# A change to a kernel

A Trainium2 kernel in Tile for eight cores. Each change is traced through the code before it is run; then its result is given, and at the end why.

## The inputs

From the reference program:

~~~python
D_MODEL = 1024
BATCH = 1
SEQ = 512
DEPTH = 1
LRU_WIDTH = D_MODEL // 2
LRU_BLOCKS = 8
LRU_BLOCK = LRU_WIDTH // LRU_BLOCKS
CONV_WIDTH = 4
LRU_C = 8.0
NSA_HEADS = 8
HEAD_DIM = 64
NSA_WIDTH = NSA_HEADS * HEAD_DIM
NSA_KV_HEADS = 2
NSA_GROUP = NSA_HEADS // NSA_KV_HEADS
KV_WIDTH = NSA_KV_HEADS * HEAD_DIM
N_BRANCH = 3
CMP_STRIDE = 16
CMP_BLOCK = 2 * CMP_STRIDE
CMP_HIDDEN = 256
SEL_BLOCK = 64
SEL_TOPK = 16
WINDOW = 512
Q_BLOCK = 128
SEL_Q_CHUNK = 16
MIX_WIDTH = LRU_WIDTH + NSA_WIDTH
IN_SPLITS = (LRU_WIDTH, LRU_WIDTH, NSA_WIDTH, KV_WIDTH, KV_WIDTH, KV_WIDTH, KV_WIDTH, KV_WIDTH, KV_WIDTH, N_BRANCH * NSA_HEADS, NSA_WIDTH)
IN_WIDTH = sum(IN_SPLITS)
ATTN_SCALE = HEAD_DIM ** -0.5
NEG_INF = -1e30
FORCE = 1e6
EPS = 1e-6
kernel_name = 'hymba_rglru_nsa_alibi_adaln_block'
~~~

## The kernel

This version passes the check below. Parts that the changes do not touch are left out, as marked.

~~~python
from concourse import mybir
import concourse.bass as bass
GROUPS = [list(range(8))]
ALL = ("core_a", "core_b", "hbm")
BF = mybir.dt.bfloat16
F32 = mybir.dt.float32
FR = mybir.dt.float32r
OP = mybir.AluOpType
AF = mybir.ActivationFunctionType
AX = mybir.AxisListType
NEG = -1e30
EPS = 1e-6
def input_shard_spec():
    return {
# ... lines 15 to 19 left out
        "b_rg_a": (None, ALL),
        "w_rg_x": (None, ALL, None, None),
        "b_rg_x": (None, ALL),
# ... lines 23 to 25 left out
        "g_out_lru": (None, ALL),
        "g_out_nsa": (None, ALL),
    }
def kernel(tc, ins, outs):
    nc = tc.nc
    out = outs[0]
    V, S, G, PE = nc.vector, nc.scalar, nc.gpsimd, nc.tensor
    def act(o, i, f, bias=None, scale=None, accum=None):
        kw = {}
        if bias is not None:
            kw["bias"] = bias
        if scale is not None:
            kw["scale"] = scale
        if accum is not None:
            kw["accum_out"] = accum
        return S.activation(out=o, in_=i, func=f, **kw)
    def ts(o, i, s1, s2, op0, op1=None):
        if op1 is None:
            return V.tensor_scalar(out=o, in0=i, scalar1=s1, scalar2=None, op0=op0)
        return V.tensor_scalar(out=o, in0=i, scalar1=s1, scalar2=s2, op0=op0, op1=op1)
    def tt(o, a, b, op):
        return V.tensor_tensor(out=o, in0=a, in1=b, op=op)
    def stt(o, a, s, b, op0, op1):
        return V.scalar_tensor_tensor(out=o, in0=a, scalar=s, in1=b, op0=op0, op1=op1)
    def mm(o, l, r, start, stop, skip=False):
        if skip:
            return PE.matmul(out=o, lhsT=l, rhs=r, start=start, stop=stop, skip_group_check=True)
        return PE.matmul(out=o, lhsT=l, rhs=r, start=start, stop=stop)
    with (
        tc.sbuf_pool(name="sb", bufs=1) as sb,
        tc.sbuf_pool(name="wk", bufs=3) as wk,
        tc.psum_pool(name="pt", bufs=2) as pt,
        tc.psum_pool(name="pm", bufs=6) as pm,
    ):
        ALLENG = {mybir.EngineType.SP, mybir.EngineType.Pool, mybir.EngineType.PE, mybir.EngineType.Activation, mybir.EngineType.DVE}
# ... lines 61 to 66 stand in the diff
        xt = sb.tile([128, 4, 1024], BF, name="xt")
        w_cmp = sb.tile([128, 8, 2, 64], BF, name="w_cmp")
        w_l = sb.tile([128, 8, 2, 64], BF, name="w_l")
        w_qk = sb.tile([128, 8, 192], BF, name="w_qk")
        w_vz = sb.tile([128, 8, 216], BF, name="w_vz")
        w1k = sb.tile([128, 16, 64], BF, name="w1k")
        w1v = sb.tile([128, 16, 64], BF, name="w1v")
        w2 = sb.tile([128, 4, 64], BF, name="w2")
        wol = sb.tile([128, 4, 1024], BF, name="wol")
        won = sb.tile([128, 4, 1024], BF, name="won")
        wg = sb.tile([128, 2, 128], BF, name="wg")
        xr = sb.tile([128, 512], BF, name="xr")
# ... lines 79 to 82 left out
        idf = sb.tile([128, 128], F32, name="idf")
        def tpose(o, i, n):
            PE.transpose(o, i, idn[0:n, 0:n])
        def tposef(o, i, n):
            PE.transpose(o, i, idf[0:n, 0:n])
        cau = sb.tile([128, 128], BF, name="cau")
        cmk = sb.tile([128, 4, 31], BF, name="cmk")
        val = sb.tile([128, 4], F32, name="val")
        slp = sb.tile([128, 8], F32, name="slp")
        slc = sb.tile([128, 1], F32, name="slc")
        ones = sb.tile([128, 128], BF, name="ones")
        zer = sb.tile([128, 64], BF, name="zer")
        qkT = sb.tile([65, 3, 512], FR, name="qkT")
        kcT = sb.tile([65, 32], FR, name="kcT")
# ... lines 97 to 99 left out
        epst = sb.tile([128, 1], F32, name="epst")
# ... lines 101 to 105 left out
        modf = mod[:].rearrange("p a b -> p (a b)")
        hT = sb.tile([128, 8, 512], BF, name="hT")
# ... lines 108 to 111 left out
        VN = ["conv_b", "b_rg_a", "b_rg_x", "lru_lambda", "g_q", "g_k_slc", "g_k_win", "g_k_cmp", "g_out_lru"]
        def vload(eng, nm):
            n = 4 + VN.index(nm)
            eng.dma_start(out=vecs[n:n + 1], in_=ins[nm][0].unsqueeze(0).unsqueeze(0).to_broadcast([1, 2, 64]))
        def sumsq(eng, i, lo, hi, o):
            junk = wk.tile([128, 1024], BF, name="junk")
            if eng is S:
                act(junk[:, lo:hi], xt[:, i, lo:hi], AF.Square, accum=o)
            else:
                V.scalar_tensor_tensor(out=junk[:, lo:hi], in0=xt[:, i, lo:hi], scalar=1.0, in1=xt[:, i, lo:hi], op0=OP.mult, op1=OP.mult, accum_out=o)
        def rstd(i, n):
            act(rsx[:, i:i + n], ssx[:, i:i + n], AF.Ln, bias=epst[:], scale=1.0 / 1024)
            act(rsx[:, i:i + n], rsx[:, i:i + n], AF.Exp, scale=-0.5)
        def xdiag(i):
            ts(dgx[:, i, :], idn[:], rsx[:, i:i + 1], None, OP.mult)
# ... lines 127 to 131 left out
        S.preload_act_table_set("natural_log_exp_and_others")
        S.dma_start(out=rows[0:8, :], in_=ins["norm_g"][0].rearrange("(r p) -> r p", p=128))
        S.dma_start(out=rows[8:11, :], in_=ins["b_ada"][0].rearrange("(r p) -> r p", p=128))
# ... lines 135 to 139 left out
            nc.sync.dma_start(out=xt[:, i, :], in_=ins["x"][0, i * 128:(i + 1) * 128, :])
        pdv = nc.vector.partition_id()
        psp = nc.sync.partition_id()
        grp = psp // 4
        for nm in VN[7:]:
            vload(nc.sync, nm)
        for i in range(2):
            nc.sync.dma_start(out=w_cmp[:, :, i, :], in_=wcol(grp * 64 + (1536 + 128 * i)))
        G.memset(idn[:], 0.0)
        G.affine_select(out=idn[:], in_=idn[:], compare_op=OP.not_equal, fill=1.0, base=0, pattern=[[-1, 128]], channel_multiplier=1)
# ... lines 150 to 155 stand in the diff
        G.dma_start(out=vecs[0:4], in_=ins["conv_w"][0].unsqueeze(1).to_broadcast([4, 2, 64]))
        for nm in VN[:7]:
            vload(G, nm)
        G.memset(wg[:], 0.0)
        ts(c1[:], cT[:], -1.0, 80.0, OP.mult, OP.min)
        act(c1[:], c1[:], AF.Exp)
        ts(c1[:], c1[:], 1.0, None, OP.add)
        V.reciprocal(out=c1[:], in_=c1[:])
        tt(c1[:], c1[:], cT[:], OP.mult)
        V.tensor_copy(out=sc[:, :, 0], in_=c1[:])
        tt(sc[:, :, 1], c1[:], sc[:, :, 0], OP.subtract)
        V.tensor_copy(out=idf[:], in_=idn[:])
        V.tensor_copy(out=slc[:], in_=slp[:, bass.ds(pdv, 1)])
        for b in (0, 1):
            ts(qkT[64:65, b, :], al[64:65, :], slc[64:65, :], None, OP.mult)
        ts(kcT[:, 31:32], al[0:65, 0:1], 0.0, None, OP.mult)
        ts(kcT[64:65, 0:31], alc[64:65, :], slc[64:65, :], None, OP.mult)
        with tc.collective(replica_groups=GROUPS, shared_outs=[mod[:]], sems=1) as cc:
            (rs,) = cc.sems
            G.memset(cau[:], 0.0)
            G.affine_select(out=cau[:], in_=cau[:], compare_op=OP.is_ge, fill=NEG, base=0, pattern=[[-1, 128]], channel_multiplier=1)
            G.memset(zer[:], 0.0)
            G.memset(ones[:], 1.0)
            pmod = pt.tile([128, 512], F32, name="tp")
            for k in range(8):
                if k == 4:
                    ptr = pt.tile([128, 1024], BF, name="tp")
                    tpose(ptr[:, 0:11], rows[0:11, :], 11)
                for m in range(3):
                    mm(pmod[:, 2 * m:2 * m + 2], wa[:, k, m * 128:(m + 1) * 128], sc[:, k, :], k == 0 and m == 0, k == 7, True)
# ... lines 186 to 191 stand in the diff
        sumsq(S, 0, 0, 1024, ssx[:, 0:1])
        sumsq(V, 1, 0, 1024, ssx[:, 1:2])
        V.tensor_copy(out=w_l[0:1, 0, 0, 0:1], in_=ssx[0:1, 1:2])
        rstd(0, 1)
        xdiag(0)
        xpose(0)
        sumsq(S, 2, 0, 1024, ssx[:, 2:3])
        sumsq(V, 3, 0, 640, ssx[:, 4:5])
        sumsq(S, 3, 640, 1024, ssx[:, 3:4])
# ... lines 201 to 203 left out
        tt(ssx[:, 3:4], ssx[:, 3:4], ssx[:, 4:5], OP.add)
# ... lines 205 to 216 left out
        for i in range(2):
            nc.sync.dma_start(out=w_vz[:, :, i * 64:(i + 1) * 64], in_=wcol(grp * 64 + (1920 + 256 * i)))
        nc.sync.dma_start(out=w_vz[:, :, 128:192], in_=wcol(psp * 64 + 2328))
        nc.sync.dma_start(out=w_vz[:, :, 192:216], in_=w_in[:, 2304:2328].rearrange("(k p) c -> p k c", p=128))
# ... lines 221 to 223 left out
        G.dma_start(out=posr[0:16, :], in_=ins["cmp_pos_k"][0].rearrange("(a b) d -> a (b d)", b=2))
        G.dma_start(out=posr[16:32, :], in_=ins["cmp_pos_v"][0].rearrange("(a b) d -> a (b d)", b=2))
        G.dma_start(out=gnr[:], in_=ins["g_out_nsa"][0].unsqueeze(0).to_broadcast([128, 64]))
        G.tensor_scalar(out=qkT[64:65, 2, :], in0=al[64:65, :], scalar1=0.0, scalar2=1.0, op0=OP.mult, op1=OP.add)
        G.memset(val[:], 1.0)
        G.affine_select(out=val[:], in_=val[:], compare_op=OP.is_ge, fill=0.0, base=-31, pattern=[[128, 4]], channel_multiplier=1)
        G.memset(cmk[:], 0.0)
        G.affine_select(out=cmk[:], in_=cmk[:], compare_op=OP.is_ge, fill=NEG, base=-31, pattern=[[128, 4], [-16, 31]], channel_multiplier=1)
        stt(s1[:], modf[:, 8:16], 1.0, cr[:, 0:8], OP.add, OP.mult)
        for k in range(8):
            if k % 2 == 0:
                ts(hT[:, k, :], px[k][:], s1[:, k:k + 1], modf[:, k:k + 1], OP.mult, OP.add)
            else:
                act(hT[:, k, :], px[k][:], AF.Identity, bias=modf[:, k:k + 1], scale=s1[:, k:k + 1])
        for h in range(2):
            for d in range(2):
                G.tensor_copy(out=sel[:, h, d, :], in_=idf[:, h * 64:(h + 1) * 64])
        vc_ = sb.tile([128, 16], F32, name="vcols")
        posc = sb.tile([128, 32], BF, name="posc")
        col = {nm: vc_[:, 4 + n:5 + n] for n, nm in enumerate(VN)}
        gqk = sb.tile([64, 3], F32, name="gqk")
        sp8 = sb.tile([128, 1], F32, name="sp8")
        spa = sb.tile([128, 2], F32, name="spa")
        def small_vecs():
            ptv = pt.tile([128, 1024], BF, name="tp")
            tpose(ptv[:, 0:13], vecs[0:13].rearrange("a b c -> a (b c)"), 13)
            V.tensor_copy(out=vc_[:, 0:13], in_=ptv[:, 0:13])
            ts(spa[:, 0:1], col["lru_lambda"], -1.0, 0.0, OP.mult, OP.max)
            stt(spa[:, 1:2], col["lru_lambda"], -1.0, col["lru_lambda"], OP.mult, OP.max)
            act(spa[:, 1:2], spa[:, 1:2], AF.Exp, scale=-1.0)
            act(spa[:, 1:2], spa[:, 1:2], AF.Ln, bias=1.0)
        def small_vecs2():
            ts(gqk[:], vc_[0:64, 9:12], col["g_q"][0:64], 0.125, OP.mult, OP.mult)
            tt(sp8[:], spa[:, 0:1], spa[:, 1:2], OP.add)
            ts(sp8[:], sp8[:], -8.0, None, OP.mult)
        def pos_cols():
            ptv = pt.tile([128, 1024], BF, name="tp")
            tpose(ptv[:, 0:32], posr[:], 32)
            V.tensor_copy(out=posc[:], in_=ptv[:, 0:32])
        vv = sb.tile([128, 4, 2, 64], BF, name="vv")
        zz = sb.tile([128, 4, 88], F32, name="zz")
        pqs, rqs, qns, sqs = {}, {}, {}, {}
        def qk_mm(i):
            pqs[i] = pq = pm.tile([128, 512], F32, name="mm")
            for k in range(8):
                mm(pq[:, 0:192], hT[:, k, i * 128:(i + 1) * 128], w_qk[:, k, :], k == 0, k == 7)
        def pq3(i):
            return pqs[i][:, 0:192].rearrange("p (a b) -> p a b", b=64)
        def qk_sq(i):
            sqs[i] = sq = sb.tile([128, 3, 64], F32, name=f"sq{i}")
            act(sq[:], pq3(i), AF.Square)
        def qk_red(i):
            rqs[i] = rq = sb.tile([128, 3], F32, name=f"rq{i}")
            V.tensor_reduce(out=rq[:], in_=sqs[i][:], axis=AX.X, op=OP.add)
        def qk_rs(i):
            rq = rqs[i]
            act(rq[:], rq[:], AF.Ln, bias=epst[:], scale=1.0 / 64)
            act(rq[:], rq[:], AF.Exp, scale=-0.5)
        def qk_n(i):
            qns[i] = qn = sb.tile([128, 3, 64], F32, name=f"qn{i}")
            tt(qn[:], pq3(i), rqs[i][:].unsqueeze(2).to_broadcast([128, 3, 64]), OP.mult)
        def qk_t(i):
            pqt = pt.tile([128, 512], F32, name="tp")
# ... lines 287 to 292 left out
            pv = pm.tile([128, 512], F32, name="mm")
# ... lines 294 to 297 left out
        keo = sb.tile([128, 2, 256], BF, name="keo")
        pks = [pm.tile([128, 512], F32, name="mm") for _ in range(2)]
        plx = pm.tile([128, 512], F32, name="mm")
# ... lines 301 to 310 left out
        sg = sb.tile([128, 2, 256], F32, name="sg")
        la = sb.tile([128, 256], F32, name="la")
        av = sb.tile([128, 256], F32, name="av")
        om = sb.tile([128, 256], F32, name="om")
        ix = sb.tile([128, 256], F32, name="ix")
        hs = sb.tile([128, 256], F32, name="hs")
        hl = sb.tile([128, 1], F32, name="hl")
        zc = sb.tile([128, 256], F32, name="zc")
        zs = sb.tile([128, 256], F32, name="zs")
        sqh = sb.tile([128, 4, 2, 64], BF, name="sqh")
        ssl = sb.tile([128, 8], F32, name="ssl")
        yl = sb.tile([64, 8, 64], BF, name="yl")
        yla = sb.tile([128, 4, 64], BF, name="yla")
        sla = sb.tile([128, 8], F32, name="sla")
        box = {}
        def conv(j):
            stt(xc[:] if j < 3 else xcb[:], plx[:, j:j + 256], vc_[:, j:j + 1], xc[:], OP.mult, OP.add)
        def lru_gates_mm():
            box["g"] = pg = pm.tile([128, 2, 256], F32, name="mm")
            for t in range(2):
                mm(pg[:, t, :], wg[:, t, :], xcb[:], True, True)
# ... lines 332 to 338 left out
        def lru_z_mm():
            box["z"] = pz = pm.tile([128, 512], F32, name="mm")
# ... lines 341 to 349 left out
        def lru_ss():
            pss = [pm.tile([128, 512], F32, name="mm") for _ in range(2)]
            for hh in range(2):
                hp = hh * 64
# ... lines 354 to 361 left out
        hidE = sb.tile([128, 8, 31], BF, name="hidE")
        def mlp_mm():
            pb = pm.tile([128, 512], F32, name="mm")
# ... lines 365 to 367 left out
            ph = pm.tile([128, 512], F32, name="mm")
# ... lines 369 to 383 left out
        sz = sb.tile([128, 4, 88], F32, name="sz")
        gl = sb.tile([128, 4, 3], F32, name="gl")
        zn = sb.tile([128, 4, 64], F32, name="zn")
# ... lines 387 to 390 left out
        su4 = sb.tile([128, 4, 2], F32, name="su4")
        cf4 = sb.tile([128, 4, 2], F32, name="cf4")
        o4 = sb.tile([128, 4, 64], F32, name="o4")
        yb4 = sb.tile([128, 4, 64], BF, name="yb4")
        ssn4 = sb.tile([128, 4], F32, name="ssn4")
        yn = sb.tile([64, 8, 64], BF, name="yn")
        yna = sb.tile([128, 4, 64], BF, name="yna")
        ssn = sb.tile([128, 8], F32, name="ssn")
        sna = sb.tile([128, 8], F32, name="sna")
        pss_, nms, pes, pts, pTs, pavs = {}, {}, {}, {}, {}, {}
        def a_s(i, b):
            nk = (i + 1) * 128
            pss_[i, b] = ps = pm.tile([128, 512], F32, name="mm")
            mm(ps[:, 0:nk], qkT[:, 2, i * 128:(i + 1) * 128], qkT[:, b, 0:nk], True, False, True)
            mm(ps[:, nk - 128:nk], idn[:], cau[:], False, True, True)
        def a_max(i, b):
            nk = (i + 1) * 128
            nms[i, b] = nm = sb.tile([128, 1], F32, name=f"nm{i}{b}")
            V.tensor_reduce(out=nm[:], in_=pss_[i, b][:, 0:nk], axis=AX.X, op=OP.max, negate=True)
        def a_exp(i, b):
            nk = (i + 1) * 128
            pes[i, b] = pe = sb.tile([128, 512], BF, name=f"pe{i}{b}")
            act(pe[:, 0:nk], pss_[i, b][:, 0:nk], AF.Exp, bias=nms[i, b][:], accum=su4[:, i, b:b + 1])
        def a_t(i, b):
            pts[i, b] = ptt = pt.tile([128, 1024], BF, name="tp")
            for j in range(i + 1):
                tpose(ptt[:, j * 128:(j + 1) * 128], pes[i, b][:, j * 128:(j + 1) * 128], 128)
        def a_cp(i, b, eng):
            nk = (i + 1) * 128
            pTs[i, b] = pT = sb.tile([128, 512], BF, name=f"pT{i}{b}")
            if eng is V:
                V.tensor_copy(out=pT[:, 0:nk], in_=pts[i, b][:, 0:nk])
            else:
                act(pT[:, 0:nk], pts[i, b][:, 0:nk], AF.Copy)
# ... lines 425 to 427 left out
        def a_av(i, b):
            if b == 0:
                pavs[i] = pm.tile([128, 512], F32, name="mm")
# ... lines 431 to 438 left out
        def a_sq(i):
            osq = sb.tile([128, 64], F32, name=f"osq{i}")
            act(osq[:], o4[:, i], AF.Square, accum=ssn4[:, i:i + 1])
        def a_y(i, n):
            tt(yb4[:, i:i + n], o4[:, i:i + n], zn[:, i:i + n], OP.mult)
        def a_yt(i, n, eng):
            pyt = pt.tile([128, 1024], BF, name="tp")
# ... lines 446 to 454 left out
        ksq = sb.tile([31, 64], F32, name="ksq")
        kss = sb.tile([31, 1], F32, name="kss")
        kcn = sb.tile([31, 64], F32, name="kcn")
        cm = sb.tile([128, 4], F32, name="cm")
        ce = sb.tile([128, 4, 31], F32, name="ce")
        cp = sb.tile([128, 4, 31], BF, name="cp")
        cpT = sb.tile([31, 512], BF, name="cpT")
        oc = sb.tile([128, 4, 64], F32, name="oc")
        def c_kv():
            V.tensor_copy(out=hsel[:], in_=hidE[:, bass.ds((pdv // 4) * 4, 4), :])
            box["k"] = pkc = pm.tile([128, 512], F32, name="mm")
            for q in range(4):
                mm(pkc[0:31, 0:64], hsel[0:64, q, :], w2[0:64, q, :], q == 0, q == 3)
            box["v"] = pvc = pm.tile([128, 512], F32, name="mm")
            for q in range(4):
                mm(pvc[0:31, 0:64], hsel[64:128, q, :], w2[64:128, q, :], q == 0, q == 3)
            act(ksq[:], pkc[0:31, 0:64], AF.Square, accum=kss[:])
            act(kss[:], kss[:], AF.Ln, bias=epst[0:31], scale=1.0 / 64)
            act(kss[:], kss[:], AF.Exp, scale=-0.5)
        def c_kn():
            V.tensor_copy(out=vcm[:], in_=box["v"][0:31, 0:64])
            ts(kcn[:], box["k"][0:31, 0:64], kss[:], None, OP.mult)
        def c_kt():
            pct = pt.tile([128, 512], F32, name="tp")
            tposef(pct[0:64, 0:31], kcn[:], 31)
            ts(kcT[0:64, 0:31], pct[0:64, 0:31], gqk[:, 2:3], None, OP.mult)
        def c_s():
            psc = pm.tile([128, 512], F32, name="mm")
            box["s"] = pscv = psc[:, 0:128].rearrange("p (a b) -> p a b", a=4)
            for i in range(4):
                mm(pscv[:, i, :], qkT[:, 2, i * 128:(i + 1) * 128], kcT[:], True, False, True)
                mm(pscv[:, i, 0:31], idn[:], cmk[:, i, :], False, True, True)
        def c_max():
            V.tensor_reduce(out=cm[:], in_=box["s"][:, :, 0:31], axis=AX.X, op=OP.max)
            tt(ce[:], box["s"][:, :, 0:31], cm[:].unsqueeze(2).to_broadcast([128, 4, 31]), OP.subtract)
            act(cp[:], ce[:], AF.Exp)
        def c_t():
            box["t"] = pcp = pt.tile([128, 1024], BF, name="tp")
            for i in range(4):
                tpose(pcp[0:31, i * 128:(i + 1) * 128], cp[:, i, :], 128)
        def c_sum():
            V.tensor_reduce(out=cm[:], in_=cp[:], axis=AX.X, op=OP.add)
            V.reciprocal(out=cm[:], in_=cm[:])
            tt(cm[:], cm[:], val[:], OP.mult)
            tt(cm[:], cm[:], gl[:, :, 0], OP.mult)
        def c_cp():
            act(cpT[:], box["t"][0:31, 0:512], AF.Copy)
        def c_av():
            box["c"] = pcv = pm.tile([128, 512], F32, name="mm")
            for i in range(4):
                mm(pcv[:, i * 64:(i + 1) * 64], cpT[:, i * 128:(i + 1) * 128], vcm[:], i == 0, True, True)
        def c_oc():
            tt(oc[:], box["c"][:, 0:256].rearrange("p (a b) -> p a b", a=4), cm[:].unsqueeze(2).to_broadcast([128, 4, 64]), OP.mult)
        gb = sb.tile([128, 512], F32, name="gb")
        rl = sb.tile([128, 1], F32, name="rl")
        rn = sb.tile([128, 1], F32, name="rn")
        base = sb.tile([128, 512], F32, name="base")
# ... lines 512 to 514 left out
        dgg = sb.tile([128, 8, 128], BF, name="dgg")
        def gate_rows():
            pgb = pm.tile([128, 512], F32, name="mm")
            for k in range(8):
                hp = (k // 4) * 64
                mm(pgb[hp:hp + 64, (k % 4) * 128:(k % 4) * 128 + 128], ones[:, 0:64], dgg[:, k, :], True, True, True)
            act(gb[:], pgb[:], AF.Copy)
        def rowrms(o, src):
            V.tensor_reduce(out=o, in_=src, axis=AX.X, op=OP.add)
            act(o, o, AF.Ln, bias=epst[:], scale=1.0 / 512)
            act(o, o, AF.Exp, scale=-0.5)
        def outproj(y, w):
            p = pm.tile([128, 512], F32, name="mm")
            for r in range(4):
                for hh in range(2):
                    mm(p[hh * 64:hh * 64 + 64, :], y[:, r, :], w[:, r, hh * 512:(hh + 1) * 512], r == 0, r == 3)
            return p
        box2 = {}
        def opencoll(outs_, k):
            box2["cm"] = cmgr = tc.collective(replica_groups=GROUPS, shared_outs=outs_, sems=k)
            box2["cc"] = cmgr.__enter__()
        def uncoll():
            box2["cm"].__exit__(None, None, None)
# ... lines 538 to 540 left out
        for k in range(3):
            lx_mm(k)
        for k in range(3, 8):
            cmp_mm(k)
            lx_mm(k)
        nc.sync.dma_start(out=w2[0:64], in_=ins["cmp_w2_k"][0].rearrange("(q p) c -> p q c", p=64))
        nc.sync.dma_start(out=w2[64:128], in_=ins["cmp_w2_v"][0].rearrange("(q p) c -> p q c", p=64))
        for hh in range(2):
            nc.sync.dma_start(out=xr[hh * 64:hh * 64 + 64, :], in_=ins["x"][0, bass.ds(psp * 64, 64), hh * 512:(hh + 1) * 512])
# ... lines 550 to 640 stand in the diff
        act(av[:], la[:], AF.Exp)
# ... lines 642 to 651 stand in the diff
        n = cc.remote_dma_broadcast_einops(hidE[:], hid[:], remote_sem=cc.sems[0], repeat="R p f -> S p R f")
# ... lines 653 to 832 stand in the diff
        a_y(0, 2)
        a_sq(0)
        a_sq(1)
        pyt01 = pt.tile([128, 1024], BF, name="tp")
        for j in range(2):
            tpose(pyt01[0:64, j * 128:(j + 1) * 128], yb4[:, 0 + j], 128)
        act(yn[:, 0:4, :].rearrange("p a b -> p (a b)"), pyt01[0:64, 0:256], AF.Copy)
        pss = pm.tile([128, 512], F32, name="mm")
        for h in range(2):
            mm(pss[:, h * 4:h * 4 + 4], sel[:, h].rearrange("p a b -> p (a b)"), ssn4[:], h == 0, True, True)
        V.tensor_copy(out=ssn[:].rearrange("p (i h) -> p h i", h=2), in_=pss[:, 0:8].rearrange("p (h i) -> p h i", h=2))
        cc = box2["cc"]
        n1 = cc.remote_dma_broadcast_einops(yna[:], yn[:], remote_sem=cc.sems[0], rearrange="R (p q) S f -> S (R p) q f", sizes={"q": 4})
        n2 = cc.remote_dma_broadcast_einops(sna[:].unsqueeze(2), ssn[:].unsqueeze(2), remote_sem=cc.sems[1], rearrange="R p S f -> S p R f")
        cc.wait_inc(cc.sems[0], n1, acquire=[yna[:]])
        cc.wait_inc(cc.sems[1], n2, acquire=[sna[:]])
        uncoll()
        with tc.collective(replica_groups=GROUPS, shared_outs=[rall[:]], sems=1) as cc:
            (rs,) = cc.sems
            pn = outproj(yna, won)
            rowrms(rn[:], sna[:])
            stt(f1[:], pn[:], rn[:], gb[:], OP.mult, OP.mult)
            tt(res[:], f1[:], base[:], OP.add)
            n = cc.remote_dma_broadcast_einops(rall[:], res[:], remote_sem=rs, repeat="R p f -> S p R f")
# ... lines 857 to 859 left out
        S.dma_start(out=ov[1], in_=rall[64:128])
        manual.__exit__(None, None, None)
~~~

## The check

Each version is built for the chip and then run in the instruction-level simulator with its race detector on. The run must end, and the outputs must be finite and agree with the reference within bounds. A version can fail by a data race, a semaphore race, a deadlock, NaN or inf, wrong values, a read of memory that it has not written, or a refusal by the build. The simulator fills memory that was never written with NaN and refuses most reads of bytes that still belong to an earlier tile. Tile gives a tile its slot at its first write; tiles of one tag take their slots in the order in which the code first writes them, while other ready work may be reordered; a deadlock over slots is found when the kernel is built.

## Change 1, to the kernel above

~~~diff
--- before.py
+++ after.py
@@ -61,6 +61,9 @@
         cT = sb.tile([128, 8], BF, name="cT")
         rows = sb.tile([32, 128], BF, name="rows")
         vecs = sb.tile([32, 2, 64], BF, name="vecs")
+        tA = sb.tile([128, 256], F32, name="tA")
+        tB = sb.tile([128, 256], F32, name="tB")
+        tC = sb.tile([128, 256], F32, name="tC")
         posr = sb.tile([32, 128], BF, name="posr")
         gnr = sb.tile([128, 64], BF, name="gnr")
         wa = sb.tile([128, 8, 384], BF, name="wa")
@@ -150,6 +153,8 @@
         for h in range(8):
             G.memset(slp[:, h:h + 1], 2.0 ** (-(h + 1)))
         G.memset(epst[:], EPS)
+        G.memset(tB[:], 2.0)
+        G.memset(tC[:], 2.0)
         G.memset(al[0:64, 0:1], 0.0)
         G.iota(al[64:65, :], pattern=[[1, 512]], base=-256, channel_multiplier=0, allow_small_or_imprecise_dtypes=True)
         G.iota(alc[64:65, :], pattern=[[16, 31]], base=31 - 256, channel_multiplier=0, allow_small_or_imprecise_dtypes=True)
@@ -186,6 +191,17 @@
             V.tensor_copy(out=cr[:, 0:11], in_=ptr[:, 0:11])
             V.tensor_reduce(out=modm[:], in_=pmod[:, 0:6].rearrange("p (a b) -> p a b", b=2), axis=AX.X, op=OP.add)
             tt(modm[:], modm[:], cr[:, 8:11], OP.add)
+            G.tensor_tensor(out=tA[:, 0:3], in0=tB[:, 0:3], in1=tC[:, 0:3], op=OP.pow)
+            G.tensor_tensor(out=tA[:, 0:31], in0=tB[:, 0:31], in1=tC[:, 0:31], op=OP.pow)
+            G.tensor_tensor(out=tA[:, 0:256], in0=tB[:, 0:256], in1=tC[:, 0:256], op=OP.pow)
+            G.tensor_tensor(out=tA[:, 0:256], in0=tB[:, 0:256], in1=tC[:, 0:256], op=OP.divide)
+            G.tensor_tensor(out=tA[:, 0:3], in0=tB[:, 0:3], in1=tC[:, 0:3], op=OP.divide)
+            G.tensor_tensor(out=tA[:, 0:3], in0=tB[:, 0:3], in1=tC[:, 0:3], op=OP.mult)
+            G.tensor_scalar(out=tA[:, 0:3], in0=tB[:, 0:3], scalar1=1.0, scalar2=3.0, op0=OP.mult, op1=OP.add)
+            G.tensor_scalar(out=tA[:, 0:256], in0=tB[:, 0:256], scalar1=1.0, scalar2=3.0, op0=OP.mult, op1=OP.add)
+            V.tensor_tensor(out=tA[:, 0:256], in0=tB[:, 0:256], in1=tC[:, 0:256], op=OP.divide)
+            V.reciprocal(out=tA[:, 0:256], in_=tB[:, 0:256])
+            V.tensor_tensor(out=tA[:, 0:256], in0=tB[:, 0:256], in1=tC[:, 0:256], op=OP.mult)
             n = cc.remote_dma_broadcast_einops(mod[:], modm[:], remote_sem=rs, repeat="R p f -> S p R f")
             cc.wait_inc(rs, n, acquire=[mod[:]])
         px = [pm.tile([128, 512], F32, name="mm") for _ in range(6)] + [pt.tile([128, 512], F32, name="tp") for _ in range(2)]
@@ -550,91 +566,91 @@
         nc.sync.dma_start(out=wol[:], in_=ins["w_out"][0, 0:512, :].rearrange("(p q) c -> p q c", q=4))
         ptv = pt.tile([128, 1024], BF, name="tp")
         tpose(ptv[:, 0:13], vecs[0:13].rearrange("a b c -> a (b c)"), 13)
+        act(keo[:, 1, :], pks[1][:, 0:256], AF.Copy)
+        opencoll([hidE[:]], 1)
+        qk_mm(2)
         act(keo[:, 0, :], pks[0][:, 0:256], AF.Copy)
-        opencoll([hidE[:]], 1)
-        qk_mm(0)
-        act(keo[:, 1, :], pks[1][:, 0:256], AF.Copy)
         V.tensor_copy(out=vc_[:, 0:13], in_=ptv[:, 0:13])
         stt(spa[:, 1:2], col["lru_lambda"], -1.0, col["lru_lambda"], OP.mult, OP.max)
         ts(spa[:, 0:1], col["lru_lambda"], -1.0, 0.0, OP.mult, OP.max)
         act(xc[:], plx[:, 0:256], AF.Identity, bias=col["conv_b"], scale=vc_[:, 0:1])
         ts(gqk[:], vc_[0:64, 9:12], col["g_q"][0:64], 0.125, OP.mult, OP.mult)
         qk_mm(1)
-        G.tensor_scalar(out=dgg[:, 2, :], in0=idf[:], scalar1=modf[:, 18:19], scalar2=None, op0=OP.mult)
+        G.tensor_scalar(out=dgg[:, 6, :], in0=idf[:], scalar1=modf[:, 22:23], scalar2=None, op0=OP.mult)
         act(spa[:, 1:2], spa[:, 1:2], AF.Exp, scale=-1.0)
         act(spa[:, 1:2], spa[:, 1:2], AF.Ln, bias=1.0)
         conv(1)
-        qk_sq(0)
-        G.tensor_scalar(out=dgg[:, 1, :], in0=idf[:], scalar1=modf[:, 17:18], scalar2=None, op0=OP.mult)
+        qk_sq(2)
+        G.tensor_scalar(out=dgg[:, 5, :], in0=idf[:], scalar1=modf[:, 21:22], scalar2=None, op0=OP.mult)
         ptp = pt.tile([128, 1024], BF, name="tp")
         tpose(ptp[:, 0:32], posr[:], 32)
         conv(2)
-        qk_mm(3)
+        qk_mm(0)
         qk_sq(1)
         V.tensor_copy(out=posc[:], in_=ptp[:, 0:32])
+        G.tensor_scalar(out=dgg[:, 7, :], in0=idf[:], scalar1=modf[:, 23:24], scalar2=None, op0=OP.mult)
+        conv(3)
+        qk_mm(3)
+        tt(sp8[:], spa[:, 0:1], spa[:, 1:2], OP.add)
+        qk_red(1)
+        G.tensor_scalar(out=dgg[:, 2, :], in0=idf[:], scalar1=modf[:, 18:19], scalar2=None, op0=OP.mult)
+        qk_sq(0)
+        ts(sp8[:], sp8[:], -8.0, None, OP.mult)
+        qk_red(2)
+        act(rqs[1][:], rqs[1][:], AF.Ln, bias=epst[:], scale=1.0 / 64)
+        lru_gates_mm()
+        G.tensor_scalar(out=dgg[:, 1, :], in0=idf[:], scalar1=modf[:, 17:18], scalar2=None, op0=OP.mult)
+        qk_red(0)
+        act(rqs[1][:], rqs[1][:], AF.Exp, scale=-0.5)
+        qk_sq(3)
+        pv2 = pm.tile([128, 512], F32, name="mm")
+        for k in range(8):
+            mm(pv2[:, 0:216], hT[:, k, 256:384], w_vz[:, k, :], k == 0, k == 7)
+        ts(sg[:, 0, :], box["g"][:, 0, :], col["b_rg_a"], -40.0, OP.add, OP.max)
+        act(rqs[0][:], rqs[0][:], AF.Ln, bias=epst[:], scale=1.0 / 64)
         G.tensor_scalar(out=dgg[:, 4, :], in0=idf[:], scalar1=modf[:, 20:21], scalar2=None, op0=OP.mult)
-        conv(3)
-        qk_mm(2)
-        tt(sp8[:], spa[:, 0:1], spa[:, 1:2], OP.add)
-        qk_red(0)
-        G.tensor_scalar(out=dgg[:, 5, :], in0=idf[:], scalar1=modf[:, 21:22], scalar2=None, op0=OP.mult)
-        qk_sq(3)
-        ts(sp8[:], sp8[:], -8.0, None, OP.mult)
-        qk_red(1)
-        act(rqs[0][:], rqs[0][:], AF.Ln, bias=epst[:], scale=1.0 / 64)
-        lru_gates_mm()
-        G.tensor_scalar(out=dgg[:, 3, :], in0=idf[:], scalar1=modf[:, 19:20], scalar2=None, op0=OP.mult)
+        act(rqs[2][:], rqs[2][:], AF.Ln, bias=epst[:], scale=1.0 / 64)
+        ts(sg[:, 1, :], box["g"][:, 1, :], col["b_rg_x"], -40.0, OP.add, OP.max)
+        act(rqs[0][:], rqs[0][:], AF.Exp, scale=-0.5)
+        act(rqs[2][:], rqs[2][:], AF.Exp, scale=-0.5)
+        G.tensor_scalar(out=dgg[:, 0, :], in0=idf[:], scalar1=modf[:, 16:17], scalar2=None, op0=OP.mult)
         qk_red(3)
-        act(rqs[0][:], rqs[0][:], AF.Exp, scale=-0.5)
-        qk_sq(2)
-        pv0 = pm.tile([128, 512], F32, name="mm")
-        for k in range(8):
-            mm(pv0[:, 0:216], hT[:, k, 0:128], w_vz[:, k, :], k == 0, k == 7)
-        act(rqs[1][:], rqs[1][:], AF.Ln, bias=epst[:], scale=1.0 / 64)
-        ts(sg[:, 0, :], box["g"][:, 0, :], col["b_rg_a"], -40.0, OP.add, OP.max)
-        G.tensor_scalar(out=dgg[:, 0, :], in0=idf[:], scalar1=modf[:, 16:17], scalar2=None, op0=OP.mult)
-        act(rqs[3][:], rqs[3][:], AF.Ln, bias=epst[:], scale=1.0 / 64)
-        ts(sg[:, 1, :], box["g"][:, 1, :], col["b_rg_x"], -40.0, OP.add, OP.max)
-        act(rqs[3][:], rqs[3][:], AF.Exp, scale=-0.5)
-        act(rqs[1][:], rqs[1][:], AF.Exp, scale=-0.5)
-        G.tensor_scalar(out=dgg[:, 7, :], in0=idf[:], scalar1=modf[:, 23:24], scalar2=None, op0=OP.mult)
-        qk_red(2)
         pb = pm.tile([128, 512], F32, name="mm")
         for j in range(16):
             mm(pb[0:64, 0:1], w1k[:, j, :], posc[:, j:j + 1], j == 0, j == 15)
             mm(pb[64:128, 0:1], w1v[:, j, :], posc[:, 16 + j:17 + j], j == 0, j == 15)
         act(sg[:], sg[:], AF.Exp, scale=-1.0)
-        qk_n(3)
-        G.tensor_scalar(out=dgg[:, 6, :], in0=idf[:], scalar1=modf[:, 22:23], scalar2=None, op0=OP.mult)
+        qk_n(1)
+        G.tensor_scalar(out=dgg[:, 3, :], in0=idf[:], scalar1=modf[:, 19:20], scalar2=None, op0=OP.mult)
         qk_n(0)
         ph = pm.tile([128, 512], F32, name="mm")
         for j in range(16):
             for kv, w1 in ((0, w1k), (1, w1v)):
                 mm(ph[kv * 64:kv * 64 + 64, 0:31], w1[:, j, :], keo[:, kv, j:j + 241:8], j == 0, j == 15)
         act(sg[:], sg[:], AF.Ln, bias=1.0)
-        qk_n(1)
+        qk_n(2)
         V.tensor_copy(out=hb[:], in_=pb[:, 0:1])
-        ts(zz[:, 0, :], pv0[:, 128:216], -40.0, None, OP.max)
+        ts(zz[:, 2, :], pv2[:, 128:216], -40.0, None, OP.max)
         lru_z_mm()
         act(sg[:], sg[:], AF.Exp, scale=-1.0)
         ts(z[:], ph[:, 0:31], hb[:], None, OP.add)
         tt(ga[:], z[:], z[:], OP.mult)
         ts(ga[:], ga[:], 0.044715, 1.0, OP.mult, OP.add)
-        act(rqs[2][:], rqs[2][:], AF.Ln, bias=epst[:], scale=1.0 / 64)
+        act(rqs[3][:], rqs[3][:], AF.Ln, bias=epst[:], scale=1.0 / 64)
         stt(ga[:], ga[:], -1.5957691216057308, z[:], OP.mult, OP.mult)
         G.tensor_tensor(out=ix[:], in0=sg[:, 1, :], in1=xcb[:], op=OP.mult)
         ts(ga[:], ga[:], 80.0, None, OP.min)
-        act(rqs[2][:], rqs[2][:], AF.Exp, scale=-0.5)
+        act(rqs[3][:], rqs[3][:], AF.Exp, scale=-0.5)
         ts(la[:], sg[:, 0, :], sp8[:], -1e-7, OP.mult, OP.min)
-        pqt0 = pt.tile([128, 512], F32, name="tp")
+        pqt2 = pt.tile([128, 512], F32, name="tp")
         for b in (2, 0, 1):
-            tposef(pqt0[0:64, b * 128:(b + 1) * 128], qns[0][:, b, :], 128)
-        act(vv[:, 0], pv0[:, 0:128].rearrange("p (a b) -> p a b", b=64), AF.Copy)
+            tposef(pqt2[0:64, b * 128:(b + 1) * 128], qns[2][:, b, :], 128)
+        act(vv[:, 2], pv2[:, 0:128].rearrange("p (a b) -> p a b", b=64), AF.Copy)
         act(ga[:], ga[:], AF.Exp)
         lru_z_ts()
-        pqt3 = pt.tile([128, 512], F32, name="tp")
+        pqt1 = pt.tile([128, 512], F32, name="tp")
         for b in (2, 0, 1):
-            tposef(pqt3[0:64, b * 128:(b + 1) * 128], qns[3][:, b, :], 128)
+            tposef(pqt1[0:64, b * 128:(b + 1) * 128], qns[1][:, b, :], 128)
         act(om[:], la[:], AF.Exp, scale=2.0)
         ts(ga[:], ga[:], 1.0, None, OP.add)
         V.reciprocal(out=ga[:], in_=ga[:])
@@ -642,10 +658,10 @@
         pv3 = pm.tile([128, 512], F32, name="mm")
         for k in range(8):
             mm(pv3[:, 0:216], hT[:, k, 384:512], w_vz[:, k, :], k == 0, k == 7)
-        qk_n(2)
+        qk_n(3)
         act(om[:], om[:], AF.Ln, bias=1.0, scale=-1.0)
         tt(hid[:], ga[:], z[:], OP.mult)
-        tt(qkT[0:64, 0:2, 384:512], pqt3[0:64, 0:256].rearrange("p (a b) -> p a b", a=2),
+        tt(qkT[0:64, 0:2, 128:256], pqt1[0:64, 0:256].rearrange("p (a b) -> p a b", a=2),
            gqk[:, 0:2].unsqueeze(2).to_broadcast([64, 2, 128]), OP.mult)
         act(zs[:], zc[:], AF.Exp, scale=-1.0)
         cc = box2["cc"]
@@ -653,180 +669,180 @@
         cc.wait_inc(cc.sems[0], n, acquire=[hidE[:]])
         uncoll()
         act(om[:], om[:], AF.Exp, scale=0.5)
-        tt(qkT[0:64, 0:2, 0:128], pqt0[0:64, 0:256].rearrange("p (a b) -> p a b", a=2),
+        tt(qkT[0:64, 0:2, 256:384], pqt2[0:64, 0:256].rearrange("p (a b) -> p a b", a=2),
            gqk[:, 0:2].unsqueeze(2).to_broadcast([64, 2, 128]), OP.mult)
         opencoll([yla[:], sla[:]], 2)
-        pv2 = pm.tile([128, 512], F32, name="mm")
+        pv0 = pm.tile([128, 512], F32, name="mm")
         for k in range(8):
-            mm(pv2[:, 0:216], hT[:, k, 256:384], w_vz[:, k, :], k == 0, k == 7)
+            mm(pv0[:, 0:216], hT[:, k, 0:128], w_vz[:, k, :], k == 0, k == 7)
         act(zs[:], zs[:], AF.Ln, bias=1.0)
         ts(zz[:, 3, :], pv3[:, 128:216], -40.0, None, OP.max)
+        act(qkT[0:64, 2, 256:384], pqt2[0:64, 256:384], AF.Copy)
+        act(zs[:], zs[:], AF.Exp, scale=-1.0)
+        pqt3 = pt.tile([128, 512], F32, name="tp")
+        for b in (2, 0, 1):
+            tposef(pqt3[0:64, b * 128:(b + 1) * 128], qns[3][:, b, :], 128)
+        G.tensor_tensor(out=ix[:], in0=ix[:], in1=om[:], op=OP.mult)
+        act(qkT[0:64, 2, 128:256], pqt1[0:64, 256:384], AF.Copy)
+        ts(zz[:, 0, :], pv0[:, 128:216], -40.0, None, OP.max)
+        act(vv[:, 0], pv0[:, 0:128].rearrange("p (a b) -> p a b", b=64), AF.Copy)
+        stt(zc[:], zc[:], col["g_out_lru"], zs[:], OP.mult, OP.mult)
+        pqt0 = pt.tile([128, 512], F32, name="tp")
+        for b in (2, 0, 1):
+            tposef(pqt0[0:64, b * 128:(b + 1) * 128], qns[0][:, b, :], 128)
+        act(vv[:, 3], pv3[:, 0:128].rearrange("p (a b) -> p a b", b=64), AF.Copy)
         act(qkT[0:64, 2, 384:512], pqt3[0:64, 256:384], AF.Copy)
-        act(zs[:], zs[:], AF.Exp, scale=-1.0)
-        pqt2 = pt.tile([128, 512], F32, name="tp")
-        for b in (2, 0, 1):
-            tposef(pqt2[0:64, b * 128:(b + 1) * 128], qns[2][:, b, :], 128)
-        G.tensor_tensor(out=ix[:], in0=ix[:], in1=om[:], op=OP.mult)
-        act(qkT[0:64, 2, 0:128], pqt0[0:64, 256:384], AF.Copy)
-        ts(zz[:, 2, :], pv2[:, 128:216], -40.0, None, OP.max)
-        act(vv[:, 2], pv2[:, 0:128].rearrange("p (a b) -> p a b", b=64), AF.Copy)
-        stt(zc[:], zc[:], col["g_out_lru"], zs[:], OP.mult, OP.mult)
-        pqt1 = pt.tile([128, 512], F32, name="tp")
-        for b in (2, 0, 1):
-            tposef(pqt1[0:64, b * 128:(b + 1) * 128], qns[1][:, b, :], 128)
-        act(vv[:, 3], pv3[:, 0:128].rearrange("p (a b) -> p a b", b=64), AF.Copy)
-        act(qkT[0:64, 2, 256:384], pqt2[0:64, 256:384], AF.Copy)
-        tt(qkT[0:64, 0:2, 256:384], pqt2[0:64, 0:256].rearrange("p (a b) -> p a b", a=2),
+        tt(qkT[0:64, 0:2, 384:512], pqt3[0:64, 0:256].rearrange("p (a b) -> p a b", a=2),
            gqk[:, 0:2].unsqueeze(2).to_broadcast([64, 2, 128]), OP.mult)
         pv1 = pm.tile([128, 512], F32, name="mm")
         for k in range(8):
             mm(pv1[:, 0:216], hT[:, k, 128:256], w_vz[:, k, :], k == 0, k == 7)
-        act(qkT[0:64, 2, 128:256], pqt1[0:64, 256:384], AF.Copy)
+        act(qkT[0:64, 2, 0:128], pqt0[0:64, 256:384], AF.Copy)
         V.tensor_tensor_scan(out=hs[0:64], data0=av[0:64], data1=ix[0:64], initial=0.0, op0=OP.mult, op1=OP.add)
         V.tensor_copy(out=hsel[:], in_=hidE[:, bass.ds((pdv // 4) * 4, 4), :])
-        a_s(0, 1)
+        pgb = pm.tile([128, 512], F32, name="mm")
+        for k in range(8):
+            hp = (k // 4) * 64
+            mm(pgb[hp:hp + 64, (k % 4) * 128:(k % 4) * 128 + 128], ones[:, 0:64], dgg[:, k, :], True, True, True)
         V.tensor_copy(out=hl[64:128], in_=hs[0:64, 255:256])
         V.tensor_tensor_scan(out=hs[64:128], data0=av[64:128], data1=ix[64:128], initial=hl[64:128], op0=OP.mult, op1=OP.add)
         act(vv[:, 1], pv1[:, 0:128].rearrange("p (a b) -> p a b", b=64), AF.Copy)
         pkc = pm.tile([128, 512], F32, name="mm")
         for q in range(4):
             mm(pkc[0:31, 0:64], hsel[0:64, q, :], w2[0:64, q, :], q == 0, q == 3)
-        a_s(0, 0)
-        act(ksq[:], pkc[0:31, 0:64], AF.Square, accum=kss[:])
+        tt(qkT[0:64, 0:2, 0:128], pqt0[0:64, 0:256].rearrange("p (a b) -> p a b", a=2),
+           gqk[:, 0:2].unsqueeze(2).to_broadcast([64, 2, 128]), OP.mult)
         pvc = pm.tile([128, 512], F32, name="mm")
         for q in range(4):
             mm(pvc[0:31, 0:64], hsel[64:128, q, :], w2[64:128, q, :], q == 0, q == 3)
-        tt(qkT[0:64, 0:2, 128:256], pqt1[0:64, 0:256].rearrange("p (a b) -> p a b", a=2),
-           gqk[:, 0:2].unsqueeze(2).to_broadcast([64, 2, 128]), OP.mult)
-        pgb = pm.tile([128, 512], F32, name="mm")
-        for k in range(8):
-            hp = (k // 4) * 64
-            mm(pgb[hp:hp + 64, (k % 4) * 128:(k % 4) * 128 + 128], ones[:, 0:64], dgg[:, k, :], True, True, True)
-        act(kss[:], kss[:], AF.Ln, bias=epst[0:31], scale=1.0 / 64)
+        act(sqh[:], hs[:].rearrange("p (a b) -> p a b", a=4).unsqueeze(2).to_broadcast([128, 4, 2, 64]), AF.Square)
         G.tensor_tensor(out=yl[:, 4:8, :].rearrange("p a b -> p (a b)"), in0=hs[64:128, :], in1=zc[64:128, :], op=OP.mult)
-        act(sqh[:], hs[:].rearrange("p (a b) -> p a b", a=4).unsqueeze(2).to_broadcast([128, 4, 2, 64]), AF.Square)
         V.tensor_tensor(out=yl[:, 0:4, :].rearrange("p a b -> p (a b)"), in0=hs[0:64, :], in1=zc[0:64, :], op=OP.mult)
+        a_s(3, 1)
         ts(zz[:, 1, :], pv1[:, 128:216], -40.0, None, OP.max)
-        act(kss[:], kss[:], AF.Exp, scale=-0.5)
-        a_max(0, 1)
-        a_s(3, 1)
-        a_max(0, 0)
-        act(sz[:], zz[:], AF.Exp, scale=-1.0)
-        ts(kcn[:], pkc[0:31, 0:64], kss[:], None, OP.mult)
+        act(ksq[:], pkc[0:31, 0:64], AF.Square, accum=kss[:])
         V.tensor_copy(out=vcm[:], in_=pvc[0:31, 0:64])
-        a_exp(0, 1)
+        act(gb[:], pgb[:], AF.Copy)
         V.tensor_copy(out=won[0:1, 0, 0:1], in_=hsel[0:1, 0, 0:1])
         nc.sync.dma_start(out=won[:], in_=ins["w_out"][0, 512:1024, :].rearrange("(p q) c -> p q c", q=4))
-        pct = pt.tile([128, 512], F32, name="tp")
-        tposef(pct[0:64, 0:31], kcn[:], 31)
+        a_s(3, 0)
         a_max(3, 1)
-        a_s(3, 0)
-        a_exp(0, 0)
-        act(sz[:], sz[:], AF.Ln, bias=1.0)
+        act(kss[:], kss[:], AF.Ln, bias=epst[0:31], scale=1.0 / 64)
+        act(sz[:], zz[:], AF.Exp, scale=-1.0)
+        pssl1 = pm.tile([128, 512], F32, name="mm")
+        for s in range(4):
+            mm(pssl1[:, s:s + 1], sqh[64:128, s].rearrange("p a b -> p (a b)"), ones[64:128, 0:1], True, True, True)
         pssl0 = pm.tile([128, 512], F32, name="mm")
         for s in range(4):
             mm(pssl0[:, s:s + 1], sqh[0:64, s].rearrange("p a b -> p (a b)"), ones[0:64, 0:1], True, True, True)
-        ts(kcT[0:64, 0:31], pct[0:64, 0:31], gqk[:, 2:3], None, OP.mult)
-        pssl1 = pm.tile([128, 512], F32, name="mm")
-        for s in range(4):
-            mm(pssl1[:, s:s + 1], sqh[64:128, s].rearrange("p a b -> p (a b)"), ones[64:128, 0:1], True, True, True)
         a_max(3, 0)
+        act(kss[:], kss[:], AF.Exp, scale=-0.5)
+        a_s(2, 1)
         a_exp(3, 1)
-        c_s()
+        ts(kcn[:], pkc[0:31, 0:64], kss[:], None, OP.mult)
+        V.tensor_copy(out=ssl[:, 0:4], in_=pssl0[:, 0:4])
         V.tensor_copy(out=ssl[:, 4:8], in_=pssl1[:, 0:4])
-        V.tensor_copy(out=ssl[:, 0:4], in_=pssl0[:, 0:4])
-        act(sz[:], sz[:], AF.Exp, scale=-1.0)
-        V.reciprocal(out=cf4[:, 0], in_=su4[:, 0])
+        a_exp(3, 0)
+        a_s(2, 0)
+        a_max(2, 1)
         cc = box2["cc"]
         n1 = cc.remote_dma_broadcast_einops(yla[:], yl[:], remote_sem=cc.sems[0], rearrange="R (p q) S f -> S (R p) q f", sizes={"q": 4})
         n2 = cc.remote_dma_broadcast_einops(sla[:].unsqueeze(2), ssl[:].unsqueeze(2), remote_sem=cc.sems[1], rearrange="R p S f -> S p R f")
         cc.wait_inc(cc.sems[0], n1, acquire=[yla[:]])
         cc.wait_inc(cc.sems[1], n2, acquire=[sla[:]])
         uncoll()
-        a_s(2, 1)
-        a_exp(3, 0)
-        V.tensor_reduce(out=cm[:], in_=box["s"][:, :, 0:31], axis=AX.X, op=OP.max)
-        G.tensor_tensor(out=zn[:], in0=zz[:, :, 0:64], in1=sz[:, :, 0:64], op=OP.mult)
-        a_s(2, 0)
-        tt(ce[:], box["s"][:, :, 0:31], cm[:].unsqueeze(2).to_broadcast([128, 4, 31]), OP.subtract)
-        a_max(2, 1)
-        act(gb[:], pgb[:], AF.Copy)
+        pct = pt.tile([128, 512], F32, name="tp")
+        tposef(pct[0:64, 0:31], kcn[:], 31)
         a_s(1, 1)
-        G.tensor_tensor(out=zn[:], in0=zn[:], in1=gnr[:].unsqueeze(1).to_broadcast([128, 4, 64]), op=OP.mult)
+        opencoll([yna[:], sna[:]], 2)
         a_max(2, 0)
+        act(sz[:], sz[:], AF.Ln, bias=1.0)
         a_s(1, 0)
         a_exp(2, 1)
+        ts(kcT[0:64, 0:31], pct[0:64, 0:31], gqk[:, 2:3], None, OP.mult)
+        a_s(0, 1)
+        a_max(1, 1)
+        a_s(0, 0)
+        a_exp(2, 0)
+        a_max(1, 0)
         a_t(3, 1)
-        a_max(1, 1)
-        opencoll([yna[:], sna[:]], 2)
+        a_max(0, 1)
+        c_s()
+        a_max(0, 0)
+        a_exp(1, 1)
+        V.reciprocal(out=cf4[:, 3], in_=su4[:, 3])
+        V.reciprocal(out=cf4[:, 2], in_=su4[:, 2])
+        a_exp(1, 0)
+        a_t(3, 0)
+        V.tensor_reduce(out=cm[:], in_=box["s"][:, :, 0:31], axis=AX.X, op=OP.max)
+        a_exp(0, 1)
+        tt(ce[:], box["s"][:, :, 0:31], cm[:].unsqueeze(2).to_broadcast([128, 4, 31]), OP.subtract)
+        pl = outproj(yla, wol)
+        a_exp(0, 0)
+        a_cp(3, 0, V)
         act(cp[:], ce[:], AF.Exp)
-        a_t(3, 0)
-        a_max(1, 0)
-        a_exp(2, 0)
+        V.reciprocal(out=cf4[:, 1], in_=su4[:, 1])
+        a_cp(3, 1, S)
+        V.reciprocal(out=cf4[:, 0], in_=su4[:, 0])
+        V.tensor_reduce(out=rl[:], in_=sla[:], axis=AX.X, op=OP.add)
         V.tensor_reduce(out=cm[:], in_=cp[:], axis=AX.X, op=OP.add)
+        V.reciprocal(out=cm[:], in_=cm[:])
+        act(sz[:], sz[:], AF.Exp, scale=-1.0)
+        tt(cm[:], cm[:], val[:], OP.mult)
+        act(rl[:], rl[:], AF.Ln, bias=epst[:], scale=1.0 / 512)
         V.tensor_copy(out=gl[:], in_=sz[:, :, 64:88].rearrange("p i (a b) -> p i a b", b=8)[:, :, :, bass.ds(pdv, 1)].rearrange("p i a o -> p i (a o)"))
-        a_cp(3, 0, V)
-        a_exp(1, 1)
-        V.reciprocal(out=cm[:], in_=cm[:])
+        G.tensor_tensor(out=zn[:], in0=zz[:, :, 0:64], in1=sz[:, :, 0:64], op=OP.mult)
+        act(rl[:], rl[:], AF.Exp, scale=-0.5)
+        c_t()
+        tt(cf4[:, 1], cf4[:, 1], gl[:, 1, 1:3], OP.mult)
         tt(cf4[:, 0], cf4[:, 0], gl[:, 0, 1:3], OP.mult)
-        c_t()
-        tt(cm[:], cm[:], val[:], OP.mult)
-        a_exp(1, 0)
-        V.reciprocal(out=cf4[:, 3], in_=su4[:, 3])
         tt(cm[:], cm[:], gl[:, :, 0], OP.mult)
-        V.reciprocal(out=cf4[:, 2], in_=su4[:, 2])
+        tt(cf4[:, 2], cf4[:, 2], gl[:, 2, 1:3], OP.mult)
         tt(cf4[:, 3], cf4[:, 3], gl[:, 3, 1:3], OP.mult)
-        tt(cf4[:, 2], cf4[:, 2], gl[:, 2, 1:3], OP.mult)
-        pl = outproj(yla, wol)
-        V.tensor_reduce(out=rl[:], in_=sla[:], axis=AX.X, op=OP.add)
+        stt(base[:], pl[:], rl[:], gb[:], OP.mult, OP.mult)
+        a_t(2, 1)
         c_cp()
-        V.reciprocal(out=cf4[:, 1], in_=su4[:, 1])
-        tt(cf4[:, 1], cf4[:, 1], gl[:, 1, 1:3], OP.mult)
-        a_cp(3, 1, S)
-        act(rl[:], rl[:], AF.Ln, bias=epst[:], scale=1.0 / 512)
-        act(rl[:], rl[:], AF.Exp, scale=-0.5)
-        a_t(2, 1)
-        stt(base[:], pl[:], rl[:], gb[:], OP.mult, OP.mult)
-        a_t(1, 1)
-        c_av()
-        a_cp(2, 1, S)
+        G.tensor_tensor(out=zn[:], in0=zn[:], in1=gnr[:].unsqueeze(1).to_broadcast([128, 4, 64]), op=OP.mult)
         a_av(3, 0)
         a_av(3, 1)
+        tt(base[:], base[:], xr[:], OP.add)
+        a_cp(2, 1, S)
+        a_t(1, 1)
+        a_t(2, 0)
         a_cp(1, 1, S)
-        tt(base[:], base[:], xr[:], OP.add)
-        a_t(2, 0)
+        c_av()
+        a_cp(2, 0, V)
+        a_t(1, 0)
         c_oc()
-        a_t(1, 0)
-        stt(o4[:, 3], pavs[3][:, 0:64], cf4[:, 3, 0:1], oc[:, 3], OP.mult, OP.add)
-        a_cp(2, 0, V)
-        a_cp(1, 0, V)
         a_t(0, 1)
-        stt(o4[:, 3], pavs[3][:, 64:128], cf4[:, 3, 1:2], o4[:, 3], OP.mult, OP.add)
         a_av(2, 0)
         a_av(2, 1)
+        a_cp(1, 0, V)
         a_cp(0, 1, S)
-        a_y(3, 1)
-        a_sq(3)
+        stt(o4[:, 3], pavs[3][:, 0:64], cf4[:, 3, 0:1], oc[:, 3], OP.mult, OP.add)
         a_t(0, 0)
+        stt(o4[:, 3], pavs[3][:, 64:128], cf4[:, 3, 1:2], o4[:, 3], OP.mult, OP.add)
         a_av(1, 0)
         a_av(1, 1)
         stt(o4[:, 2], pavs[2][:, 0:64], cf4[:, 2, 0:1], oc[:, 2], OP.mult, OP.add)
         a_cp(0, 0, V)
-        pyt3 = pt.tile([128, 1024], BF, name="tp")
-        for j in range(1):
-            tpose(pyt3[0:64, j * 128:(j + 1) * 128], yb4[:, 3 + j], 128)
+        a_sq(3)
         stt(o4[:, 2], pavs[2][:, 64:128], cf4[:, 2, 1:2], o4[:, 2], OP.mult, OP.add)
         act(o4[:, 1], pavs[1][:, 0:64], AF.Copy, scale=cf4[:, 1, 0:1])
         a_av(0, 0)
         a_av(0, 1)
+        a_y(3, 1)
         a_y(2, 1)
         a_sq(2)
-        V.tensor_copy(out=yn[:, 6:8, :].rearrange("p a b -> p (a b)"), in_=pyt3[0:64, 0:128])
+        pyt3 = pt.tile([128, 1024], BF, name="tp")
+        for j in range(1):
+            tpose(pyt3[0:64, j * 128:(j + 1) * 128], yb4[:, 3 + j], 128)
+        stt(o4[:, 1], pavs[1][:, 64:128], cf4[:, 1, 1:2], o4[:, 1], OP.mult, OP.add)
+        act(o4[:, 0], pavs[0][:, 0:64], AF.Copy, scale=cf4[:, 0, 0:1])
         pyt2 = pt.tile([128, 1024], BF, name="tp")
         for j in range(1):
             tpose(pyt2[0:64, j * 128:(j + 1) * 128], yb4[:, 2 + j], 128)
-        stt(o4[:, 1], pavs[1][:, 64:128], cf4[:, 1, 1:2], o4[:, 1], OP.mult, OP.add)
-        act(o4[:, 0], pavs[0][:, 0:64], AF.Copy, scale=cf4[:, 0, 0:1])
+        V.tensor_copy(out=yn[:, 6:8, :].rearrange("p a b -> p (a b)"), in_=pyt3[0:64, 0:128])
         act(yn[:, 4:6, :].rearrange("p a b -> p (a b)"), pyt2[0:64, 0:128], AF.Copy)
         stt(o4[:, 0], pavs[0][:, 64:128], cf4[:, 0, 1:2], o4[:, 0], OP.mult, OP.add)
         tt(o4[:, 0:2], o4[:, 0:2], oc[:, 0:2], OP.add)
~~~

### Trace

1. The diff, in order.
   - Hunk 1 adds three SBUF tiles tA, tB, tC, [128, 256] F32, in pool sb.
   - Hunk 2 adds Pool memsets of tB and tC to 2.0.
   - Hunk 3 adds eight Pool and three Vector instructions writing tA, inside the first collective, before the broadcast of modm.
   - Hunk 4 reorders the q/k and v/z row blocks (now 2, 1, 0, 3 for qk_mm), the dgg diagonals and the keo copies.
   - Hunk 5 swaps qk_n(2) for qk_n(3) and pqt3 for pqt1.
   - Hunk 6 reorders everything from hidE's wait to the yn copies: a_s order 3, 2, 1, 0, pgb earlier, the yna collective opened earlier. Pool tags "mm" (6 slots) and "tp" (2 slots) are affected.

2. Hunks 1 to 3, bytes: three tiles of 1024 bytes add 3 KiB per partition. The total cannot be formed, since other tiles are left out; the growth is small.

3. Are the new operands written and legal? tB and tC are fully memset before any read. The ops read `tB[:, 0:3]` to `tB[:, 0:256]`, inside the width. Every operand is in SBUF from partition 0, so GpSimd's ban on PSUM is respected and the Vector ops with two inputs start in one quadrant. The results are 4, 1, 5 or 0.5, finite. `OP.pow` and `OP.divide` on Pool are the least ordinary operands; the Trainium skill does not list which elementwise ops Pool accepts, so a small refusal risk stays.

4. Does tA race between Pool and Vector? Pool writes it eight times, then Vector three times. These are tracked tile writes, so Tile orders the write-after-write; nothing reads tA. The ops touch neither mod, modm nor rs, so the count n and its `cc.wait_inc(rs, n, ...)` are untouched. Closed.

5. Hunk 4, statistics. For row 2: `qk_mm(2)`, `qk_sq(2)`, `qk_red(2)`, Ln, Exp, then `qk_n(2)`. For row 1: red, Ln, Exp, then `qk_n(1)`. For row 0: `qk_red(0)` precedes its Ln. Row 3: `qk_sq(3)`, `qk_red(3)`, Ln, Exp, and `qk_n(3)` in hunk 5. Every rqs and qns dictionary entry exists before use. dgg indices come as 6, 5, 7, 2, 1, 4, 0, 3: all eight, with columns 16 + k of modf each time.

6. Slots of "mm", first trips. Order: the two pks and plx, then pq2, pq1, pq0 fill six. pq3 takes a pks slot, already copied to keo. The gate tile takes the other pks slot and pv2 takes plx's, whose last reader `conv(3)` stands before it. pb needs at worst pq2: does it block its own release? `qk_n(2)` is written after pb and ph, but it is a Vector instruction needing only rqs[2] and pq2; the Vector instructions before it read pq tiles, the gate tile and rqs. The copy of pb to hb stands behind `qk_n(2)`, not in front. No cycle. ph takes pq1 and the z tile takes pq0, both freed by qk_n written earlier.

7. Middle trips. pv3 needs at worst pq3, whose `qk_n(3)` follows it in code but needs nothing of pv3; the Vector work ahead reads pv2, ph, pb and the z tile. pv0 needs at worst the gate tile, pv1 pv2, pgb pb, pkc ph, pvc z. Scores (3,1) and (3,0) take pv3 and pv0, with zz and vv copies written. pssl1 takes pv1; pssl0 needs at worst pgb, whose `act(gb[:], pgb[:], AF.Copy)` now stands before it.

8. Last trips. Scores (2,1) need at worst pkc: ksq, then kss Ln and Exp, then kcn. kss Exp precedes `a_exp(3, 1)` on Scalar, and kcn's Vector predecessors are a_max(3, 1) and a_max(3, 0), already fed. Scores (2,0) need at worst pvc, after vcm. Rows (1,1), (1,0) need at worst the row-3 scores, after both a_exp(3). (0,1), (0,0) need at worst pssl1 and pssl0, after the ssl copies. c_s needs at worst (2,1), pl (2,0), pavs[3] (1,1), c_av (1,0), pavs[2] and pavs[1] row 0, pavs[0] c_s after ce, pss pl after base. Every releasing reader is written earlier.

9. Slots of "tp": ptv, ptp, pqt2, pqt1, pqt3, pqt0, pct, (3,1), (3,0), pcp, (2,1), (1,1), (2,0), (1,0), (0,1), (0,0), pyt3, pyt2, pyt01. pqt3 needs pqt2: the tt and the act on 256:384 both precede it. pqt0 needs pqt1: likewise on 128:256. (3,1) needs pqt0, read by the act on 0:128 and the tt written after pkc. pcp needs at worst (3,1): `a_cp(3, 1, S)` precedes `c_t()`. (1,1) needs pcp: `c_cp()` precedes it. (0,0) needs at worst (1,0): `a_cp(1, 0, V)` precedes it. pyt3 and pyt2 need at worst the a_cp of row 0, and pyt01 needs pyt3's yn copy. Two slots suffice.

10. Is qkT complete before `a_s(3, 1)`, which reads columns 0 to 511? The tt writes cover 128:256, 256:384, 384:512 and lastly 0:128, just before pvc. The row-2 copies cover the same four ranges. Row 64 was written earlier. hT slices agree: pv2 256:384, pv3 384:512, pv0 0:128, pv1 128:256. A moved range would have given wrong values here; none is missing.

11. Coefficients. The four cf4 reciprocals follow both a_exp of their row. The final sz Exp now comes after the scores, but gl, zn and every cf4 multiply follow it. cm is reduced for max, read by ce, then overwritten for the sum. oc precedes the first o4[:, 3]; zn precedes `a_y(3, 1)`. gb, rl and pl precede base.

12. Collectives: each uncoll precedes the next opencoll; `opencoll([yna[:], sna[:]], 2)` moves just behind the uncoll of yla. The two waits for yla and sla keep their n1 and n2, and outproj follows the acquire. No semaphore shares change.

13. pgb's eight matmuls start separately in disjoint columns. The skill's PSUM page says a start clears bits, not data, over the bank and quadrants, and no second pass accumulates there. pssl1 and pssl0 use separate tiles for different row groups, which by the same page cannot access one bank at the same time.

14. Forecast: the riskiest new access is pb's slot on pq2, closed by `qk_n(2)` depending on nothing behind pb. The remaining doubt is a refusal of Pool's pow or divide. The added ops look like timing work, but leave the outputs intact, so a pass is expected.

Verdict before the run: it passes the check (chance of passing: 84 in 100).

### Result

The version was refused by the build.

~~~text
AssertionError: tensor_tensor on nc.gpsimd: divide with in0 dt.float32, in1 dt.float32 and out dt.float32 has no Pool-engine datapath: with a floating-point out the Pool engine runs only pow, or add, subtract and mult on floating-point inputs (neuron-cc: NCC_IBIR766 "the Pool engine only supports pow/add/subtract/mult for float TensorTensor", or NCC_IXCG966 / NCC_IXCG083 when in0 is a 32- or 64-bit integer); use nc.vector.tensor_tensor
~~~

## Why change 1 failed

Another version passed the same check. Against the failing version:

~~~diff
--- before.py
+++ after.py
@@ -194,12 +194,9 @@
             G.tensor_tensor(out=tA[:, 0:3], in0=tB[:, 0:3], in1=tC[:, 0:3], op=OP.pow)
             G.tensor_tensor(out=tA[:, 0:31], in0=tB[:, 0:31], in1=tC[:, 0:31], op=OP.pow)
             G.tensor_tensor(out=tA[:, 0:256], in0=tB[:, 0:256], in1=tC[:, 0:256], op=OP.pow)
-            G.tensor_tensor(out=tA[:, 0:256], in0=tB[:, 0:256], in1=tC[:, 0:256], op=OP.divide)
-            G.tensor_tensor(out=tA[:, 0:3], in0=tB[:, 0:3], in1=tC[:, 0:3], op=OP.divide)
             G.tensor_tensor(out=tA[:, 0:3], in0=tB[:, 0:3], in1=tC[:, 0:3], op=OP.mult)
             G.tensor_scalar(out=tA[:, 0:3], in0=tB[:, 0:3], scalar1=1.0, scalar2=3.0, op0=OP.mult, op1=OP.add)
             G.tensor_scalar(out=tA[:, 0:256], in0=tB[:, 0:256], scalar1=1.0, scalar2=3.0, op0=OP.mult, op1=OP.add)
-            V.tensor_tensor(out=tA[:, 0:256], in0=tB[:, 0:256], in1=tC[:, 0:256], op=OP.divide)
             V.reciprocal(out=tA[:, 0:256], in_=tB[:, 0:256])
             V.tensor_tensor(out=tA[:, 0:256], in0=tB[:, 0:256], in1=tC[:, 0:256], op=OP.mult)
             n = cc.remote_dma_broadcast_einops(mod[:], modm[:], remote_sem=rs, repeat="R p f -> S p R f")
~~~

The fault is in the block added after `tt(modm[:], modm[:], cr[:, 8:11], OP.add)`. Three Pool `pow` lines come first; then stands `G.tensor_tensor(out=tA[:, 0:256], in0=tB[:, 0:256], in1=tC[:, 0:256], op=OP.divide)`, with tA, tB and tC declared F32.

The message states the rule that decides the case: with a floating-point out, a Pool `tensor_tensor` runs only pow, or add, subtract and mult on floating-point inputs. Divide is outside that set, so the builder raises an assertion at that instruction. `pow` is named as allowed, and the 256-wide divide is the first of the two Pool divides in code order; the message prints no shape, so that it is this line and not the `tA[:, 0:3]` one is likely. No ordering, slot or value is involved.

The repair deletes both Pool divides, which removes the fault itself. Nothing reads tA afterwards, so no result is lost. It also deletes the Vector line with `op=OP.divide`. The message speaks only of nc.gpsimd and points to nc.vector.tensor_tensor, so whether the Vector divide would have been refused in its turn is not run. The Pool pow, mult and `tensor_scalar` lines and the Vector reciprocal and mult remain in the passing version.

On a chip. The build refuses this version, so no program exists and nothing reaches a chip.

The trace in hindsight. Step 3 went wrong. It singled out "`OP.pow` and `OP.divide` on Pool" as the least ordinary operands, then left only "a small refusal risk" because, in its words, "the Trainium skill does not list which elementwise ops Pool accepts". That treats a rule it had not found as near permission. It also lumps together two ops with opposite fates: the message allows pow and refuses divide.

The printed code gave the cue: in the lines shown, the kernel's other Pool `tensor_tensor` calls use only `OP.mult`, while eleven new instructions vary the op by engine and width, including the same divide on `V`. That the set for float out is pow, or add, subtract and mult on floating-point inputs, is known from the message.

Step 14 named the right place, "a refusal of Pool's pow or divide", yet ranked it below a slot order that step 6 had already closed. The slot orders in steps 6 to 9 contradict nothing in the result; the passing version keeps that reordering. Two sentences beside them are false by the code, without bearing on the refusal. Step 8 ends with "Every releasing reader is written earlier", but the `ts(kcn[:], pkc[0:31, 0:64], ...)` that frees pkc, at worst needed by `a_s(2, 1)`, is written after those scores; what closes that case is the step's own argument that kcn waits for nothing behind those scores. Step 13 puts pgb's eight matmuls in "disjoint columns", but k and k + 4 write the same columns; `hp` sends them to different partition halves, hence to different quadrants.

To carry over. When a change puts a new `tensor_tensor` op with a floating-point out on Pool, check that op by itself against what the engine accepts there: pow, or add, subtract and mult on floating-point inputs, and no divide.
